# Paired two-bank PSUM tiles for side projections, output projections and attention scores, with both token tiles of a head fused in the softmax and probability scaling moved to ScalarE

A Trainium2 kernel in Tile, reviewed for correctness before it was run.

## The reference

~~~python
import math
import jax, jax.numpy as jnp
from jax import lax
import numpy as np
D_MODEL = 1024
BATCH = 1
SEQ = 256
DEPTH = 2
N_A = DEPTH // 2
N_B = DEPTH - N_A
D_FF = 2816
D_RNN = 1280
N_GATE_BLOCKS = 5
GATE_BW = D_RNN // N_GATE_BLOCKS
CONV_WIDTH = 4
LRU_C = 8.0
N_HEADS = 16
HEAD_DIM = D_MODEL // N_HEADS
DILATION_PAIRS = ((128, 1), (512, 4), (2048, 16))
N_GROUPS = len(DILATION_PAIRS)
DEEPNORM_ALPHA = float((2 * DEPTH) ** 0.25)
DEEPNORM_BETA = float((8 * DEPTH) ** -0.25)
LN_EPS = 1e-5
NEG_INF = -1e30
kernel_name = "yoco_rglru_dilated_alibi_macaron_deepnorm"
def layer_norm(x, g, b):
    xf = x.astype(jnp.float32)
    mu = jnp.mean(xf, axis=-1, keepdims=True)
    xc = xf - mu
    var = jnp.mean(xc * xc, axis=-1, keepdims=True)
    y = xc * lax.rsqrt(var + LN_EPS) * g.astype(jnp.float32) + b.astype(jnp.float32)
    return y.astype(x.dtype)
def swiglu(x, w_in, w_out):
    gate, up = jnp.split(x @ w_in, 2, axis=-1)
    return (jax.nn.silu(gate) * up) @ w_out
def causal_depthwise_conv(u, w, b):
    r = u.shape[-1]
    rhs = w.astype(u.dtype)[:, None, :]
    y = lax.conv_general_dilated(
        u, rhs, window_strides=(1,), padding=[(CONV_WIDTH - 1, 0)],
        dimension_numbers=("NWC", "WIO", "NWC"), feature_group_count=r)
    return y + b.astype(u.dtype)
def rg_lru(u, gate_w, gate_b, lam):
    uf = u.astype(jnp.float32)
    bsz, s, r = uf.shape
    ublk = uf.reshape(bsz, s, N_GATE_BLOCKS, GATE_BW)
    gates = jnp.einsum("bsnc,gncd->gbsnd", ublk, gate_w.astype(jnp.float32)).reshape(2, bsz, s, r)
    gates = gates + gate_b.astype(jnp.float32)[:, None, None, :]
    rec_gate = jax.nn.sigmoid(gates[0])
    in_gate = jax.nn.sigmoid(gates[1])
    log_a = -LRU_C * rec_gate * jax.nn.softplus(-lam.astype(jnp.float32))
    a = jnp.exp(log_a)
    b = jnp.sqrt(-jnp.expm1(2.0 * log_a)) * (in_gate * uf)
    def combine(left, right):
        a1, b1 = left
        a2, b2 = right
        return a1 * a2, a2 * b1 + b2
    _, h = lax.associative_scan(combine, (a, b), axis=1)
    return h
def rglru_block(x, w_in, conv_w, conv_b, gate_w, gate_b, lam, w_out):
    y_br, u_br = jnp.split(x @ w_in, 2, axis=-1)
    y = jax.nn.gelu(y_br)
    u = causal_depthwise_conv(u_br, conv_w, conv_b)
    h = rg_lru(u, gate_w, gate_b, lam)
    return (y * h.astype(y.dtype)) @ w_out
def alibi_slopes(n):
    return jnp.exp2(-8.0 * (jnp.arange(n, dtype=jnp.float32) + 1.0) / n)
def dilated_group(q, k, v, slopes, window, dilation):
    bsz, s, h, dh = q.shape
    reach = window // dilation
    blk = reach
    unit = dilation * blk
    s_pad = -(-s // unit) * unit
    length = s_pad // dilation
    nb = length // blk
    def to_blocks(t):
        t = jnp.pad(t, ((0, 0), (0, s_pad - s), (0, 0), (0, 0)))
        t = t.reshape(bsz, length, dilation, h, dh).transpose(0, 2, 1, 3, 4)
        return t.reshape(bsz, dilation, nb, blk, h, dh)
    def with_prev(t):
        prev = jnp.pad(t, ((0, 0), (0, 0), (1, 0), (0, 0), (0, 0), (0, 0)))[:, :, :-1]
        return jnp.concatenate([prev, t], axis=3)
    qb = to_blocks(q)
    kw = with_prev(to_blocks(k))
    vw = with_prev(to_blocks(v))
    scores = jnp.einsum("bpnqhd,bpnkhd->bpnhqk", qb, kw) * (1.0 / math.sqrt(dh))
    q_idx = jnp.arange(blk)[:, None] + blk
    k_idx = jnp.arange(2 * blk)[None, :]
    dist = q_idx - k_idx
    key_abs = jnp.arange(nb)[:, None] * blk - blk + k_idx
    valid = ((dist >= 0) & (dist <= reach))[None] & (key_abs >= 0)[:, None, :]
    bias = -slopes[:, None, None] * (dist * dilation).astype(jnp.float32)[None]
    scores = jnp.where(valid[:, None], scores + bias, NEG_INF)
    m = jnp.max(scores, axis=-1, keepdims=True)
    p = jnp.exp(scores - m)
    denom = jnp.sum(p, axis=-1, keepdims=True)
    lse = (m + jnp.log(denom))[..., 0]
    out = jnp.einsum("bpnhqk,bpnkhd->bpnqhd", p / denom, vw)
    out = out.reshape(bsz, dilation, length, h, dh).transpose(0, 2, 1, 3, 4).reshape(bsz, s_pad, h, dh)[:, :s]
    lse = lse.transpose(0, 1, 2, 4, 3).reshape(bsz, dilation, length, h).transpose(0, 2, 1, 3).reshape(bsz, s_pad, h)[:, :s]
    return out, lse
def dilated_attention(x, k, v, w_q, w_o):
    bsz, s, _ = x.shape
    q = (x @ w_q).reshape(bsz, s, N_GROUPS, N_HEADS, HEAD_DIM).astype(jnp.float32)
    slopes = alibi_slopes(N_HEADS)
    outs, lses = [], []
    for g, (window, dilation) in enumerate(DILATION_PAIRS):
        o, l = dilated_group(q[:, :, g], k, v, slopes, window, dilation)
        outs.append(o)
        lses.append(l)
    wts = jax.nn.softmax(jnp.stack(lses, axis=0), axis=0)
    out = jnp.sum(wts[..., None] * jnp.stack(outs, axis=0), axis=0)
    return out.reshape(bsz, s, N_HEADS * HEAD_DIM).astype(x.dtype) @ w_o
def setup_inputs(seed: int = 0) -> dict:
    key = jax.random.key(seed)
    ks = jax.random.split(key, 20)
    f32 = jnp.float32
    nrm = lambda k, shape, scale: jax.random.normal(k, shape, f32) * scale
    x = jax.random.normal(ks[0], (BATCH, SEQ, D_MODEL), f32)
    ln_g = 1.0 + nrm(ks[1], (DEPTH, 3, D_MODEL), 0.02)
    ln_b = nrm(ks[2], (DEPTH, 3, D_MODEL), 0.02)
    ffn_w_in = nrm(ks[3], (DEPTH, 2, D_MODEL, 2 * D_FF), D_MODEL ** -0.5)
    ffn_w_out = nrm(ks[4], (DEPTH, 2, D_FF, D_MODEL), D_FF ** -0.5 * DEEPNORM_BETA)
    rg_w_in = nrm(ks[5], (N_A, D_MODEL, 2 * D_RNN), D_MODEL ** -0.5)
    rg_conv_w = nrm(ks[6], (N_A, CONV_WIDTH, D_RNN), CONV_WIDTH ** -0.5)
    rg_conv_b = nrm(ks[7], (N_A, D_RNN), 0.02)
    rg_gate_w = nrm(ks[8], (N_A, 2, N_GATE_BLOCKS, GATE_BW, GATE_BW), GATE_BW ** -0.5)
    rg_gate_b = nrm(ks[9], (N_A, 2, D_RNN), 0.02)
    a0 = jax.random.uniform(ks[10], (N_A, D_RNN), f32, 0.9, 0.999)
    rg_lam = jnp.log(a0) - jnp.log1p(-a0)
    rg_w_out = nrm(ks[11], (N_A, D_RNN, D_MODEL), D_RNN ** -0.5 * DEEPNORM_BETA)
    kv_w = nrm(ks[12], (D_MODEL, 2 * N_HEADS * HEAD_DIM), D_MODEL ** -0.5)
    attn_w_q = nrm(ks[13], (N_B, D_MODEL, N_GROUPS * N_HEADS * HEAD_DIM), D_MODEL ** -0.5)
    attn_w_o = nrm(ks[14], (N_B, N_HEADS * HEAD_DIM, D_MODEL), (N_HEADS * HEAD_DIM) ** -0.5 * DEEPNORM_BETA)
    return {
        "x": x, "ln_g": ln_g, "ln_b": ln_b, "ffn_w_in": ffn_w_in, "ffn_w_out": ffn_w_out,
        "rg_w_in": rg_w_in, "rg_conv_w": rg_conv_w, "rg_conv_b": rg_conv_b,
        "rg_gate_w": rg_gate_w, "rg_gate_b": rg_gate_b, "rg_lam": rg_lam, "rg_w_out": rg_w_out,
        "kv_w": kv_w, "attn_w_q": attn_w_q, "attn_w_o": attn_w_o,
    }
def reference(x, ln_g, ln_b, ffn_w_in, ffn_w_out, rg_w_in, rg_conv_w, rg_conv_b,
              rg_gate_w, rg_gate_b, rg_lam, rg_w_out, kv_w, attn_w_q, attn_w_o):
    bsz, s, _ = x.shape
    k_shared = None
    v_shared = None
    for layer in range(DEPTH):
        x = layer_norm(DEEPNORM_ALPHA * x + 0.5 * swiglu(x, ffn_w_in[layer, 0], ffn_w_out[layer, 0]),
                       ln_g[layer, 0], ln_b[layer, 0])
        if layer < N_A:
            j = layer
            mix = rglru_block(x, rg_w_in[j], rg_conv_w[j], rg_conv_b[j], rg_gate_w[j],
                              rg_gate_b[j], rg_lam[j], rg_w_out[j])
        else:
            j = layer - N_A
            mix = dilated_attention(x, k_shared, v_shared, attn_w_q[j], attn_w_o[j])
        x = layer_norm(DEEPNORM_ALPHA * x + mix, ln_g[layer, 1], ln_b[layer, 1])
        x = layer_norm(DEEPNORM_ALPHA * x + 0.5 * swiglu(x, ffn_w_in[layer, 1], ffn_w_out[layer, 1]),
                       ln_g[layer, 2], ln_b[layer, 2])
        if layer == N_A - 1:
            kv = (x @ kv_w).reshape(bsz, s, 2, N_HEADS, HEAD_DIM).astype(jnp.float32)
            k_shared = kv[:, :, 0]
            v_shared = kv[:, :, 1]
    return x
_drawn_inputs = setup_inputs
def setup_inputs(seed=0):
    import zlib
    import numpy as np
    out = dict(_drawn_inputs(seed))
    spreads = {}
    factors = {'rg_conv_b': 5.807, 'rg_gate_b': 46.778}
    for name, (base, spread) in spreads.items():
        noise = np.random.default_rng([zlib.crc32(name.encode()), seed]).standard_normal(out[name].shape)
        drawn = base * np.exp(spread * noise) if base else spread * noise
        out[name] = __import__('jax').numpy.asarray(drawn.astype(out[name].dtype))
    for name, factor in factors.items():
        out[name] = (out[name] * factor).astype(out[name].dtype)
    return out
~~~

## The kernel before

This version passed the check below.

~~~python
import math
from contextlib import ExitStack, contextmanager
import concourse.bass as bass
import concourse.tile as tile
from concourse import bass_utils, mybir
from concourse.masks import make_identity
from concourse._compat import with_exitstack
F32 = mybir.dt.float32
F32R = mybir.dt.float32r
AF = mybir.ActivationFunctionType
ALU = mybir.AluOpType
P = 128
SEQ = 256
NT = SEQ // P
DM = 1024
KD = DM // P
DFF = 2816
NJ = DFF // 256
KF = DFF // P
DRNN = 1280
KR = DRNN // P
NBLK = 5
HEADS = 16
HD = 64
NG = 3
NO_SYNC = mybir.DependencyInfo(mybir.DependencyClass.NoSync, mybir.DependencyReason.DATA)
DEPTH = 2
ALPHA = float((2 * DEPTH) ** 0.25)
EPS = 1e-5
BIG = 1e30
PIECE = 2048
HALF = PIECE // 2
TAIL = 3
WBUFS = 9
WARM = 17
PRE = 2
HBUFS = 6
GELU_C = 0.044715
DILATIONS = ((128, 1), (512, 4), (2048, 16))
SLOPES = [float(2.0 ** (-8.0 * (i + 1.0) / HEADS)) for i in range(HEADS)]
@with_exitstack
def trunk_kernel(
    ctx: ExitStack,
    tc: tile.TileContext,
    x: bass.AP,
    xt: bass.AP,
    ln: bass.AP,
    w_in: bass.AP,
    w_out: bass.AP,
    rg_in: bass.AP,
    u_first: bass.AP,
    rg_gate: bass.AP,
    rg_par: bass.AP,
    rg_out: bass.AP,
    k_w: bass.AP,
    v_w: bass.AP,
    q_first: bass.AP,
    q_w: bass.AP,
    o_w: bass.AP,
    dist: bass.AP,
    q_scale: bass.AP,
    out: bass.AP,
):
    nc = tc.nc
    const = ctx.enter_context(tc.tile_pool(name="const", bufs=1))
    wts = ctx.enter_context(tc.tile_pool(name="wts", bufs=WBUFS))
    act = ctx.enter_context(tc.tile_pool(name="act", bufs=1))
    work = ctx.enter_context(tc.tile_pool(name="work", bufs=2))
    small = ctx.enter_context(tc.tile_pool(name="small", bufs=3))
    psum = ctx.enter_context(tc.tile_pool(name="psum", bufs=4, space=bass.MemoryType.PSUM))
    def f32(ap):
        return ap.bitcast(F32)
    def bank(tag="mm"):
        return psum.tile([P, 512], F32, name=tag, bufs=4 if tag == "mm" else 2)
    def mm(ps, lhsT, rhs, start, stop):
        tc.keep_in_program_order(nc.tensor.matmul(ps, lhsT=lhsT, rhs=rhs, start=start, stop=stop))
    def mm3(ps, a, b, first, last):
        (ahi, alo), (bhi, blo) = a, b
        mm(ps, ahi, bhi, first, False)
        mm(ps, ahi, blo, False, False)
        mm(ps, alo, bhi, False, last)
    def turn(ps, src):
        tc.keep_in_program_order(nc.tensor.transpose(ps, src, ident))
    def func(dst_, src, f, **kw):
        tc.keep_in_program_order(nc.scalar.activation(dst_, src, f, **kw))
    def split(hi, lo, src):
        nc.scalar.copy(hi, src)
        nc.vector.tensor_tensor(lo, src, f32(hi), ALU.subtract)
    def duo(tag, bufs, pool=act, shape=(2, SEQ)):
        hi = pool.tile([P, *shape], F32R, name=f"{tag}_hi", bufs=bufs)
        lo = pool.tile([P, *shape], F32R, name=f"{tag}_lo", bufs=bufs)
        return hi, lo
    def at(pair, *idx):
        return pair[0][(slice(None),) + idx], pair[1][(slice(None),) + idx]
    barrier = {}
    def half_piece(src, low=nc.vector, cuts=1, high=nc.scalar):
        raw = wts.tile([P, HALF], F32, name="raw", bufs=4)
        w = duo("w", WBUFS, wts, (HALF,))
        for n in range(cuts):
            c = slice(n * HALF // cuts, (n + 1) * HALF // cuts)
            nc.sync.dma_start(raw[:, c], src[:, c])
            (nc.scalar.copy if high is nc.scalar else high.tensor_copy)(w[0][:, c], raw[:, c])
            i = low.tensor_tensor(out=w[1][:, c], in0=raw[:, c], in1=f32(w[0][:, c]), op=ALU.subtract)
        if low in barrier:
            tc.add_manual_dep(i.ins, barrier[low].ins.name, NO_SYNC, reason="after the LayerNorm")
        return w
    feed, ready = [], []
    def order(src, low=(nc.vector, nc.vector), cuts=1):
        feed.extend((src[:, h * HALF:(h + 1) * HALF], e, cuts) for h, e in enumerate(low))
    def pump(n=1, low=None, high=nc.scalar):
        for _ in range(min(n, len(feed))):
            src, e, cuts = feed.pop(0)
            ready.append(half_piece(src, low or e, cuts, high))
    def take(n=2):
        pump(n - len(ready))
        w, ready[:n] = ready[:n], []
        return w
    @contextmanager
    def pinned():
        traced = nc.cur_bb.bb.instructions
        start = len(traced)
        yield
        for e in (nc.scalar, nc.vector, nc.gpsimd):
            last = None
            for i in traced[start:]:
                if i.engine == e.engine:
                    if last is not None:
                        tc.add_manual_dep(i, last.name, NO_SYNC, reason="program order")
                    last = i
    def cols(w, start, n):
        h, c = divmod(start, HALF)
        return at(w[h], slice(c, c + n))
    def tok(t):
        return slice(t * P, (t + 1) * P)
    def halves(ps):
        return ps.rearrange("p (m s) -> p m s", m=2)
    xT = [act.tile([P, KD, SEQ], F32R, name=f"xT{i}") for i in range(2)]
    ident = const.tile([P, P], F32, name="ident")
    make_identity(nc, ident)
    rise = bank("y0")
    for _ in range(WARM):
        turn(rise[:, :P], ident)
    power = const.tile([P, 1], F32, name="power")
    nc.vector.memset(power, -0.5)
    xn = [act.tile([P, DM], F32, name=f"xn{t}") for t in range(NT)]
    def load_xT(*ks):
        k = slice(ks[0], ks[-1] + 1)
        raw = xn[ks[0] // 4][:, ks[0] % 4 * SEQ:(ks[-1] % 4 + 1) * SEQ].rearrange("p (k s) -> p k s", s=SEQ)
        nc.sync.dma_start(raw, xt[:, k, :])
        split(xT[0][:, k, :], xT[1][:, k, :], raw)
    par = const.tile([P, 8 * KR], F32, name="par")
    dst = const.tile([P, NG, SEQ], F32, name="dst")
    qsc = const.tile([P, HEADS // 2], F32, name="qsc")
    sp = [const.tile([P, KR], F32, name=f"sp{i}") for i in range(2)]
    def late_loads():
        for dst_, src in ((xn[0], x[tok(0), :]), (xn[1], x[tok(1), :]), (par, rg_par), (dst, dist), (qsc, q_scale)):
            tc.keep_in_program_order(nc.sync.dma_start(dst_, src))
    def softplus_prep():
        lam = par[:, 7 * KR:8 * KR]
        tmp = work.tile([P, 5, KR], F32, name="spt", tag="hh")
        t = [tmp[:, i, :] for i in range(5)]
        nc.scalar.activation(t[0], lam, AF.Abs)
        nc.scalar.activation(t[0], t[0], AF.Exp, scale=-1.0)
        nc.vector.tensor_scalar_add(t[1], t[0], 2.0)
        nc.vector.reciprocal(t[1], t[1])
        nc.vector.tensor_mul(t[1], t[0], t[1])
        nc.vector.tensor_mul(t[2], t[1], t[1])
        nc.vector.tensor_scalar_mul(t[3], t[2], 1.0 / 19.0)
        for d in (17.0, 15.0, 13.0, 11.0, 9.0, 7.0, 5.0, 3.0):
            nc.vector.scalar_tensor_tensor(t[3], t[3], 1.0 / d, t[2], ALU.add, ALU.mult)
        nc.vector.scalar_tensor_tensor(t[3], t[3], 1.0, t[1], ALU.add, ALU.mult)
        nc.vector.tensor_scalar(t[4], lam, -1.0, 0.0, ALU.mult, ALU.max)
        nc.vector.scalar_tensor_tensor(t[4], t[3], 2.0, t[4], ALU.mult, ALU.add)
        for i, f in enumerate((4.0, -8.0)):
            nc.vector.tensor_scalar_mul(sp[i], t[4], f)
    def load_ln(i, tag="o", bufs=4):
        gb = [[act.tile([P, 512], F32, name="gb", tag=f"{tag}_{('hi', 'lo')[j]}", bufs=bufs) for j in range(2)]
              for _ in range(2)]
        for r in range(2):
            for h in range(2):
                tc.keep_in_program_order(
                    nc.sync.dma_start(gb[r][h], ln[i, r, h * 512:(h + 1) * 512].partition_broadcast(P)))
        return gb
    class Norm:
        def __init__(self, t, gb):
            self.t, self.gb = t, gb
            self.st = small.tile([P, 2, 6], F32, name="st")
        def add(self, h, y):
            z = xn[self.t][:, h * 512:(h + 1) * 512]
            nc.vector.scalar_tensor_tensor(z, z, ALPHA, y, ALU.mult, ALU.add)
            nc.vector.bn_stats(self.st[:, h, :], z)
        def scale(self, last=False):
            mv = small.tile([P, 2], F32, name="mv")
            nc.vector.bn_aggr(mv, self.st)
            rs = small.tile([P, 1], F32, name="rs")
            nc.gpsimd.tensor_scalar_add(rs, mv[:, 1:2], EPS)
            barrier[nc.gpsimd] = nc.gpsimd.tensor_tensor(out=rs, in0=rs, in1=power, op=ALU.pow)
            for h in range(2):
                c = slice(h * 512, (h + 1) * 512)
                z = xn[self.t][:, c]
                nc.vector.scalar_tensor_tensor(z, z, mv[:, 0:1], self.gb[0][h], ALU.subtract, ALU.mult)
                barrier[nc.vector] = nc.vector.scalar_tensor_tensor(z, z, rs, self.gb[1][h], ALU.mult, ALU.add)
                if last:
                    nc.sync.dma_start(out[tok(self.t), c], z)
        def turn(self, h):
            pt = bank()
            for k in range(4):
                c = (4 * h + k) * P
                turn(pt[:, k * P:(k + 1) * P], xn[self.t][:, c:c + P])
            k = slice(4 * h, 4 * h + 4)
            split(xT[0][:, k, tok(self.t)], xT[1][:, k, tok(self.t)], pt.rearrange("p (k s) -> p k s", k=4))
    class Project:
        def __init__(self, lhs, n_k):
            self.lhs, self.n_k = lhs, n_k
            self.ys = {}
        def part(self, t, i, w, hs=(0, 1)):
            for h in hs:
                if t not in self.ys:
                    self.ys[t] = [bank(f"y{t}") for _ in range(2)]
                for kk in range(2):
                    k = 2 * i + kk
                    mm3(self.ys[t][h], self.lhs(t, k), cols(w, kk * DM + h * 512, 512), k == 0, k == self.n_k - 1)
        def finish(self, seqs, gb, pumps, hook=None):
            last = not feed
            pumps = list(pumps) + 4 * [0]
            pump(pumps.pop(0))
            norms = [Norm(t, gb) for t in range(NT)]
            ends = {len(seqs[1]): 0} if len(seqs[1]) < 4 else {len(seqs[1]) - 2: 0, len(seqs[1]) - 1: 1}
            for t in range(NT):
                for n, (i, w, h) in enumerate(seqs[t], 1):
                    self.part(t, i, w, (h,))
                    if t == 1 and n in ends and not last:
                        norms[0].turn(ends[n])
                        pump(pumps.pop(0))
                    if 2 * i + 2 == self.n_k:
                        norms[t].add(h, self.ys[t][h])
                        if t == 0 and h == 0:
                            pump(pumps.pop(0))
                    if t == 0 and n == 2 and hook:
                        hook()
                norms[t].scale(last)
                if t == 0:
                    pump(pumps.pop(0))
            if len(ends) == 1 and not last:
                norms[0].turn(1)
            return norms[1].turn
        def tail(self, pieces):
            return [[(i, w, h) for h in range(2) for i, w in pieces] for _ in range(NT)]
    def natural(ps, t, w, ks=range(KD)):
        for k in ks:
            mm3(ps, at(xT, k, tok(t)), cols(w[k // 4], (k % 4) * 512, 512), k == 0, k == KD - 1)
    def channel_half(ps, w, m):
        for k in range(KD):
            mm3(ps, cols(w, k * 256 + m * P, P), at(xT, k), k == 0, k == KD - 1)
    def channels(ps, w):
        for m in range(2):
            channel_half(ps[:, m * SEQ:(m + 1) * SEQ], w, m)
    def order_ffn(idx):
        for j in range(NJ):
            for q in range(2):
                order(w_in[idx, 2 * j + q], cuts=1 if idx or j or q else 2)
            if 0 <= j - 2 < NJ - TAIL:
                order(w_out[idx, j - 2])
        for i in range(NJ - TAIL, NJ):
            order(w_out[idx, i])
    def ffn(ln_i, turn_x, ahead):
        hs = {}
        later = []
        def flush(keep=0):
            while len(later) > keep:
                later.pop(0)()
        def gate(ps, t, j):
            sg = work.tile([P, 256], F32, name="sg")
            nc.scalar.activation(sg, ps[:, :256], AF.Silu)
            hh = work.tile([P, 256], F32, name="hh")
            nc.vector.scalar_tensor_tensor(hh, ps[:, 256:], 0.5, sg, ALU.mult, ALU.mult)
            def rest():
                pt = bank()
                for m in range(2):
                    turn(pt[:, m * P:(m + 1) * P], hh[:, m * P:(m + 1) * P])
                hi, lo = at(hs[j], slice(None), tok(t))
                split(hi, lo, halves(pt[:, :256]))
            later.append(rest)
        prj = Project(lambda t, k: at(hs[k // 2], k % 2, tok(t)), KF)
        for j in range(2):
            hs[j] = duo("h", HBUFS)
        if turn_x:
            gb = load_ln(ln_i)
            w = [take() for _ in range(3)]
            opened = []
            for t in range(NT):
                ps = bank()
                natural(ps, t, w[:2])
                flush()
                gate(ps, t, 0)
                if t == 0:
                    turn_x(0)
                ps = bank()
                natural(ps, t, w[2:], range(4))
                opened.append(ps)
                if t == 0:
                    turn_x(1)
            w3 = take()
            for t in range(NT):
                natural(opened[t], t, (None, w3), range(4, 8))
                flush()
                gate(opened[t], t, 1)
        else:
            with pinned():
                ps = [bank() for _ in range(NT)]
                for q in range(4):
                    if q:
                        load_xT(2 * q, 2 * q + 1)
                    else:
                        load_xT(0)
                    w = take(1)
                    if q == 0:
                        load_xT(1)
                    for t in range(NT):
                        natural(ps[t], t, {q // 2: {q % 2: w[0]}}, range(2 * q, 2 * q + 2))
                pump(PRE)
                for t in range(NT):
                    gate(ps[t], t, 0)
                pump(4 - PRE)
        for j in range(2 if turn_x else 1, NJ):
            if j > 1:
                hs[j] = duo("h", HBUFS)
            w = [take() for _ in range(2)]
            for t in range(NT):
                ps = bank()
                natural(ps, t, w)
                flush()
                gate(ps, t, j)
            if j == 4 and not turn_x:
                late_loads()
                gb = load_ln(ln_i)
                softplus_prep()
            if 0 <= j - 2 < NJ - TAIL:
                w = take()
                for t in range(NT):
                    prj.part(t, j - 2, w)
        for i in range(NJ - 2, NJ - TAIL):
            w = take()
            for t in range(NT):
                prj.part(t, i, w)
        tail = [(i, take()) for i in range(NJ - TAIL, NJ)]
        return prj.finish(prj.tail(tail), gb, (ahead,), flush)
    def natural_both(turn_x):
        w = [take() for _ in range(2)]
        ps = [bank() for _ in range(NT)]
        natural(ps[0], 0, w, range(6))
        turn_x(0)
        pump()
        natural(ps[0], 0, w, range(6, 8))
        natural(ps[1], 1, w, range(3))
        turn_x(1)
        pump()
        natural(ps[1], 1, w, range(3, 8))
        return ps
    def natural_pair(turn_x, then):
        later = []
        for t, ps in enumerate(natural_both(turn_x)):
            tmp = act.tile([P, 512], F32, name="nat", tag="o_hi", bufs=4)
            nc.scalar.copy(tmp, ps)
            def rest(t=t, tmp=tmp):
                pt = bank()
                for m in range(4):
                    turn(pt[:, m * P:(m + 1) * P], tmp[:, m * P:(m + 1) * P])
                then(t, pt.rearrange("p (m s) -> p m s", m=4))
            later.append(rest)
        return later
    ENGINES = {"v": (nc.vector, nc.scalar), "g": (nc.gpsimd, nc.scalar),
               "V": (nc.vector, nc.vector), "G": (nc.gpsimd, nc.vector)}
    RG = """pV pv pV pG r0 u2 pv pG r1 c0 pg pG c1 l0 c2 pg pG y0 y1 e1 u3 e0 g0 pV pG l1 c3 pv z0 pV Z1 pg l2 g1 u4 H0
        g2 l3 pV h1 y2 c4 pg g3 pG h2 b0 pV pG l4 pV pV b2 g4 b1 h3 h4 pV pG a01 pV pG b34 a24 a3 q0 q12 q4 y3 m1 e2
        M0 s0 m2 F0 k0 pg E3 s12 q3 m43 F1 Z2 k1 f2 s4 z3 pg y4 E4 k2 s3 o0 pv Z4 o1 pG F4 F3 pv k34 o2 T21010""".split()
    def order_recurrent():
        both = (nc.vector, nc.gpsimd)
        for s in RG:
            if s[0] == "g":
                order(rg_gate[int(s[1])], both[:1])
            elif s[0] in "uy":
                order(rg_in[int(s[1]) + (NBLK - 2 if s[0] == "u" else 0)], both)
        for i in range(NBLK):
            order(rg_out[i], both)
    def recurrent(ln_i, turn_x):
        hs = {}
        ups, ucs, uss, yps, y2s, ys, pgs, ths, ius, aas = ({} for _ in range(10))
        def tmp(name, tag, bufs=4):
            return act.tile([P, 2, SEQ], F32, name=name, tag=tag, bufs=bufs)
        sides = []
        def side():
            sides.append(bank(f"y{len(sides) % 2}"))
            return sides[-1]
        def u_half(n, eng):
            ps = side()
            channels(ps, take())
            ups[n] = halves(ps)
        def conv(n, eng):
            uc, u = tmp("uc", "h_hi", HBUFS), ups[n]
            ucs[n] = uc
            for m in range(2):
                c = 2 * n + m
                nc.scalar.activation(uc[:, m, :], u[:, m, :], AF.Identity, bias=par[:, 4 * KR + c:4 * KR + c + 1],
                                     scale=par[:, 3 * KR + c:3 * KR + c + 1])
            for m in range(2):
                c = 2 * n + m
                for d in range(1, 4):
                    w = par[:, (3 - d) * KR + c:(3 - d) * KR + c + 1]
                    nc.vector.scalar_tensor_tensor(uc[:, m, d:], u[:, m, :SEQ - d], w, uc[:, m, d:],
                                                   ALU.mult, ALU.add)
        def conv_split(n, eng):
            uss[n] = duo("h", HBUFS)
            split(uss[n][0], uss[n][1], ucs[n])
        def y_half(n, eng):
            yps[n] = side() if n < 4 else bank()
            channels(yps[n], take())
        def cubic(n, eng):
            y = ys[n] = tmp("y", *(("o_hi", 4) if n < 4 else ("h_lo", HBUFS)))
            nc.vector.tensor_copy(y, halves(yps[n]))
            y2 = y2s[n] = work.tile([P, 2, SEQ], F32, name="y2", tag="sc1")
            nc.scalar.activation(y2, y, AF.Square)
            eng.tensor_scalar(y2, y2, GELU_C, 1.0, ALU.mult, ALU.add)
            eng.tensor_mul(y2, y2, y)
        def gelu(n, eng):
            func(y2s[n], y2s[n], AF.Sigmoid, scale=2.0 * math.sqrt(2.0 / math.pi))
            eng.tensor_mul(ys[n], ys[n], y2s[n])
        def gates(n, eng):
            w = take(1)
            pgs[n] = [bank() for _ in range(2)]
            for g, pg in enumerate(pgs[n]):
                for m in range(2):
                    for k in range(2):
                        mm3(pg[:, m * SEQ:(m + 1) * SEQ], cols(w, (g * 2 + k) * 256 + m * P, P), at(uss[n], k),
                            k == 0, k == 1)
        def gate_values(n, eng):
            th = ths[n] = tmp("th", *(("o_lo", 4) if n < 4 else ("h_lo", HBUFS)))
            iu = ius[n] = tmp("iu", "kv", 16)
            for g, dst_ in enumerate((th, iu)):
                for m in range(2):
                    c = 2 * n + m
                    func(dst_[:, m, :], pgs[n][g][:, m * SEQ:(m + 1) * SEQ], AF.Sigmoid,
                         bias=par[:, (5 + g) * KR + c:(5 + g) * KR + c + 1])
            eng.tensor_mul(iu, iu, ucs[n])
        def decay(blocks, eng):
            for n in blocks:
                aas[n] = tmp("aa", "kv", 16)
                for m in range(2):
                    c = 2 * n + m
                    func(aas[n][:, m, :], ths[n][:, m, :], AF.Exp, scale=sp[1][:, c:c + 1])
                    func(ths[n][:, m, :], ths[n][:, m, :], AF.Tanh, scale=sp[0][:, c:c + 1])
        def decay_sum(blocks, eng):
            for n in blocks:
                nc.vector.scalar_tensor_tensor(ius[n], aas[n], 1.0, ius[n], ALU.add, ALU.mult)
        def root(blocks, eng):
            for n in blocks:
                func(ths[n], ths[n], AF.Sqrt)
        def root_scale(blocks, eng):
            for n in blocks:
                eng.tensor_mul(ius[n], ius[n], ths[n])
        def scan(blocks, eng):
            for n in blocks:
                for m in range(2):
                    nc.vector.tensor_tensor_scan(ths[n][:, m, :], aas[n][:, m, :], ius[n][:, m, :], 0.0,
                                                 ALU.mult, ALU.add)
        def finish(blocks, eng):
            for n in blocks:
                eng.tensor_mul(ys[n], ys[n], ths[n])
        def finish_split(blocks, eng):
            for n in blocks:
                hs[n] = kv_duo()
                split(hs[n][0], hs[n][1], ys[n])
        for n in range(2):
            ups[n] = work.tile([P, 2, SEQ], F32, name="up", tag="sc1")
        def first(t, pt):
            for n in range(2):
                nc.scalar.copy(ups[n][:, :, tok(t)], pt[:, 2 * n:2 * n + 2, :])
        rest = natural_pair(turn_x, first)
        prj = gb = None
        def out_part(i, eng):
            nonlocal prj, gb
            if prj is None:
                gb = load_ln(ln_i, "h", HBUFS)
                prj = Project(lambda t, k: at(hs[k // 2], k % 2, tok(t)), KR)
            w = take()
            for t in range(NT):
                prj.part(t, i, w)
        one = {"u": u_half, "c": conv, "l": conv_split, "y": y_half, "e": cubic, "z": gelu, "g": gates,
               "h": gate_values, "o": out_part, "r": lambda t, eng: rest[t]()}
        some = {"b": decay, "a": decay_sum, "q": root, "m": root_scale, "s": scan, "f": finish, "k": finish_split}
        for s in RG:
            if s[0] == "p":
                pump(1, *ENGINES[s[1]])
            elif s[0] == "T":
                pumps = [int(c) for c in s[1:]]
            else:
                kind, eng = s[0].lower(), nc.gpsimd if s[0].islower() else nc.vector
                if kind in some:
                    some[kind]([int(c) for c in s[1:]], eng)
                else:
                    one[kind](int(s[1:]), eng)
        tail = prj.tail([(i, take()) for i in range(NBLK - 2, NBLK)])
        return prj.finish(tail, gb, pumps)
    def kv_duo():
        return [act.tile([P, 2, SEQ], F32R, name="kv", bufs=16) for _ in range(2)]
    ATTENTION = """pG pV v0 r0 pG U2 Q2 r1 v1 pG U5 Q5 S0 U6 pg M0 pg pG E0 N0 U7 S1 M1 Q6 Q7 P0 E1 N1 b2 pg S2 U8 C0 M2 O0 U9
        D0 P1 S3 E2 M3 Q8 U10 C1 N2 O1 Q9 E3 D1 N3 U11 P2 Q10 pg pg b3 S4 C2 O2 M4 Q11 E4 U12 S5 D2 N4 P3 pg C3 Q12
        U13 pg O3 M5 P4 Q13 E5 U14 N5 pG Q14 S6 C4 M6 U15 D3 a4 pv P5 O4 E6 S7 Q15 C5 D4 M7 pg O5 U16 E7 N6 U17 P6
        N7 D5 pg a5 Q17 S8 C6 M8 P7 Q16 O6 E8 N8 U18 C7 S9 Q18 O7 D6 pg P8 U19 M9 pg pG S10 E9 D7 N9 Q19 U20 C8 M10
        P9 Q20 S11 C9 U21 O8 E10 M11 N10 O9 pg b6 pg pv D8 U22 E11 Q21 Q22 P10 C10 U23 N11 S12 D9 b7 Q23 M12 pg E12
        O10 S13 N12 J0 P11 C11 M13 D10 J4 O11 P12 E13 N13 D11 pg C12 S14 J1 pg M14 J5 pg O12 S15 E14 N14 P13 J8 D12
        C13 M15 O13 E15 N15 P14 C14 J9 J2 D13 pG O14 P15 D14 J3 C15 pv O15 J7 J6 D15 T20100""".split()
    COPIERS = {"b": nc.gpsimd, "a": nc.scalar, "v": nc.vector}
    ATTENTION_TAIL = ((3, 0), (3, 1)), ((2, 0), (3, 0), (2, 1), (3, 1))
    def keys_values(turn_x):
        ks, vs = [], []
        def keep(ps):
            v = kv_duo()
            split(v[0], v[1], halves(ps))
            vs.append([a.rearrange("p m s -> p (m s)") for a in v])
        for ps in natural_both(turn_x):
            keep(ps)
        w = [take() for _ in range(2)]
        for t in range(NT):
            ps = bank()
            natural(ps, t, w)
            keep(ps)
        for j in range(4):
            ps = bank()
            channels(ps, take())
            kt = kv_duo()
            split(kt[0], kt[1], halves(ps))
            ks.append(kt)
        return ks, vs
    def attention(kv, ln_i, turn_x):
        ks, vs = kv
        qs = [[None] * NG for _ in range(HEADS // 2)]
        kd, banks, scs, mns, prs, pts, ps_, pos_, ws = ({} for _ in range(9))
        os_ = [None] * 4
        def slot(n):
            return act.tile([P, 2, SEQ], F32R, name="q", tag=("h_hi", "h_lo")[n % 2], bufs=HBUFS)
        def q_split(q, c, src, p):
            nc.scalar.activation(q[:, 0, c], src, AF.Identity, scale=qsc[:, p:p + 1])
            nc.vector.scalar_tensor_tensor(q[:, 1, c], src, qsc[:, p:p + 1], f32(q[:, 0, c]), ALU.mult, ALU.subtract)
        def query(u):
            p, g = divmod(u, NG)
            w, = take(1)
            qs[p][g] = slot(g)
            banks["q", u] = bank()[:, :SEQ]
            for k in range(KD):
                mm3(banks["q", u], at(w, slice(k * P, (k + 1) * P)), at(xT, k), k == 0, k == KD - 1)
        def query_split(u):
            p, g = divmod(u, NG)
            q_split(qs[p][g], slice(0, SEQ), banks.pop(("q", u)), p)
        def blocks(p, eng):
            kd[p] = slot(1).rearrange("p i (e s) -> p i e s", e=2)
            for e in range(2):
                r = slice(HD * e, HD * e + HD)
                nc.gpsimd.memset(f32(kd[p][r, :, 1 - e, :]), 0.0)
                for i, k in enumerate(ks[p // 2]):
                    (eng.copy if eng is nc.scalar else eng.tensor_copy)(kd[p][r, i, e, :], k[r, p % 2, :P])
        def score(h):
            p, e = divmod(h, 2)
            r = slice(HD * e, HD * e + HD)
            tag = ("y0" if h < 12 else "mm")
            if e == 0:
                near, far = banks[p, "near"], banks[p, "far"] = bank(tag), bank(tag)
                k = [kd[p][:, i].rearrange("p e s -> p (e s)") for i in range(2)]
                for g in range(NG):
                    q = [qs[p][g][:, i, tok(0)] for i in range(2)]
                    mm3((near[:, g * SEQ:(g + 1) * SEQ] if g < 2 else far[:, SEQ:]), q, k, True, True)
            far = banks[p, "far"] if e == 0 else bank("y1")
            banks[h] = bank("y1"), far
            for g in range(NG):
                q = [qs[p][g][r, i, tok(1)] for i in range(2)]
                k = [a[r, p % 2, :] for a in ks[p // 2]]
                mm3((banks[h][0][:, g * SEQ:(g + 1) * SEQ] if g < 2 else far[:, :SEQ]), q, k, True, True)
        def least(h):
            p, e = divmod(h, 2)
            near, far = banks[p, "near"], banks[p, "far"]
            main, rest_ = banks.pop(h)
            for t in range(NT):
                nk = (t + 1) * P
                sc = scs[h, t] = work.tile([P, NG, nk], F32, name=f"sc{t}")
                mn = mns[h, t] = small.tile([P, 2], F32, name="mn")
                if t == 0:
                    ins = near.rearrange("p (g e s) -> p g e s", g=2, e=2)[:, :, e, :], \
                        far[:, SEQ + e * P:SEQ + (e + 1) * P].rearrange("p (g k) -> p g k", g=1)
                else:
                    ins = main.rearrange("p (g k) -> p g k", g=2), rest_[:, :SEQ].rearrange("p (g k) -> p g k", g=1)
                for b, (gc, ps) in enumerate(zip((slice(0, 2), slice(2, 3)), ins)):
                    nc.vector.tensor_tensor_reduce(
                        out=sc[:, gc, :], in0=ps, in1=dst[:, gc, SEQ - nk:], scale=SLOPES[h],
                        scalar=mn[:, 0:1] if b else BIG, op0=ALU.add, op1=ALU.min, accum_out=mn[:, b:b + 1])
        def exps(h):
            for t in range(NT):
                prs[h, t] = work.tile([P, SEQ], F32, name=("sg", "hh")[t]), small.tile([P, 1], F32, name="den")
                nc.scalar.activation(scs[h, t], scs[h, t], AF.Exp, bias=mns[h, t][:, 1:2], scale=-1.0,
                                     accum_out=prs[h, t][1])
        def normal(h):
            for t in range(NT):
                (pr, den), sc = prs[h, t], scs.pop((h, t))
                pr = pr[:, :(t + 1) * P]
                rd = small.tile([P, 1], F32, name="rd")
                nc.vector.reciprocal(rd, den)
                nc.vector.tensor_tensor(pr, sc[:, 0, :], sc[:, 1, :], ALU.add)
                nc.vector.tensor_tensor(pr, pr, sc[:, 2, :], ALU.add)
                nc.vector.tensor_scalar_mul(pr, pr, rd)
        def turn_p(h):
            pt = pts[h] = bank()
            turn(pt[:, 0:P], prs[h, 0][0][:, 0:P])
            turn(pt[:, P:2 * P], prs[h, 1][0][:, 0:P])
            turn(pt[:, 2 * P:3 * P], prs[h, 1][0][:, P:2 * P])
        def split_p(h):
            p = ps_[h] = duo("p", 2, work, (3 * P,))
            split(p[0], p[1], pts.pop(h)[:, :3 * P])
        def out_rows(h):
            mt, p = h // 2, ps_.pop(h)
            po = pos_[h] = bank()
            c = slice((mt % 4) * P, (mt % 4 + 1) * P)
            mm3(po[:, 0:SEQ], at(vs[2 * (mt // 4)], c), at(p, slice(0, SEQ)), True, False)
            mm3(po[:, P:SEQ], at(vs[2 * (mt // 4) + 1], c), at(p, slice(SEQ, 3 * P)), False, True)
        def out_split(h):
            mt, r = h // 2, slice(64 * (h % 2), 64 * (h % 2) + 64)
            if h % 4 == 0:
                os_[h // 4] = duo("o", 4)
            o = os_[h // 4]
            split(o[0][r, mt % 2, :], o[1][r, mt % 2, :], pos_.pop(h)[r, 0:SEQ])
        prj = None
        def project(i):
            nonlocal prj
            if prj is None:
                prj = Project(lambda t, k: at(os_[k // 2], k % 2, tok(t)), KD)
            i, t, h = i // 4, i // 2 % 2, i % 2
            if i not in ws:
                ws[i] = take()
            prj.part(t, i, ws[i], (h,))
        def first(t, pt):
            for p in range(2):
                for g in range(2):
                    if qs[p][g] is None:
                        qs[p][g] = slot(g)
                    q_split(qs[p][g], tok(t), pt[:, 2 * g + p, :], p)
        ops = {"r": lambda t: rest[t](), "U": query, "Q": query_split, "S": score, "M": least, "E": exps, "N": normal,
               "P": turn_p, "C": split_p, "O": out_rows, "D": out_split, "J": project}
        rest = natural_pair(turn_x, first)
        for s in ATTENTION:
            if s[0] == "p":
                pump(1, *ENGINES[s[1]])
            elif s[0] == "T":
                pumps = [int(c) for c in s[1:]]
            elif s[0] in COPIERS:
                blocks(int(s[1:]), COPIERS[s[0]])
            else:
                ops[s[0]](int(s[1:]))
        gb = load_ln(ln_i, "h", HBUFS)
        for i in range(4):
            if i not in ws:
                ws[i] = take()
        return prj.finish([[(i, ws[i], h) for i, h in tail] for tail in ATTENTION_TAIL], gb, pumps)
    pool2 = (nc.gpsimd, nc.gpsimd)
    order_ffn(0)
    order(u_first[0])
    order(u_first[1])
    order_recurrent()
    order_ffn(1)
    for i in range(4):
        order(v_w[i])
    for j in range(4):
        order(k_w[j])
    order_ffn(2)
    order(q_first[0])
    order(q_first[1])
    for i in range(10):
        order(q_w[i], pool2)
    for i in range(4):
        order(o_w[i], pool2)
    order_ffn(3)
    turn_x = ffn(0, None, 4)
    with pinned():
        turn_x = recurrent(1, turn_x)
    turn_x = ffn(2, turn_x, 4)
    kv = keys_values(turn_x)
    pump(6)
    turn_x = ffn(3, lambda h: None, 4)
    with pinned():
        turn_x = attention(kv, 4, turn_x)
    ffn(5, turn_x, 0)
def kernel(**inputs):
    import numpy as np
    import concourse.bacc as _bacc
    import concourse.tile as _tile
    from concourse import mybir as _mybir
    from concourse.bass_utils import run_bass_kernel_spmd as _run
    a = {k: np.asarray(v) for k, v in inputs.items()}
    def rows2(w):
        return w.reshape(-1, 2, P, DM).transpose(0, 2, 1, 3).reshape(-1, P, PIECE)
    def cols256(w):
        return w.reshape(KD, P, -1, 256).transpose(2, 1, 0, 3).reshape(-1, P, PIECE)
    def cols512(w):
        return w.reshape(2, 4, P, -1, 512).transpose(3, 0, 2, 1, 4).reshape(-1, P, PIECE)
    def per_channel(v):
        return v.reshape(-1, KR, P).transpose(2, 0, 1).reshape(P, -1)
    x = a["x"].reshape(SEQ, DM)
    rg_in = a["rg_w_in"].reshape(DM, 2 * DRNN)
    w_in = a["ffn_w_in"].reshape(4, 2, 4, P, 2, NJ, 256).transpose(0, 5, 1, 3, 2, 4, 6)
    w_out = a["ffn_w_out"].reshape(4, KF // 2, 2, P, DM).transpose(0, 1, 3, 2, 4)
    gate = a["rg_gate_w"].reshape(2, NBLK, 2, P, 256).transpose(1, 3, 0, 2, 4)
    par = np.concatenate(
        [per_channel(a[n].reshape(-1, DRNN)) for n in ("rg_conv_w", "rg_conv_b", "rg_gate_b", "rg_lam")], axis=1)
    kvw = a["kv_w"]
    q_w = a["attn_w_q"].reshape(KD, P, NG, HEADS // 2, P).transpose(3, 2, 1, 0, 4)
    q_first = q_w[:2, :2].transpose(3, 2, 1, 0, 4).reshape(DM, 512)
    q_rest = np.concatenate([q_w[:2, 2], q_w[2:].reshape(-1, P, KD, P)])
    d = np.arange(P, SEQ)[:, None] - np.arange(SEQ)[None, :]
    cols = []
    for win, dil in DILATIONS:
        ok = (d >= 0) & (d <= win) & (d % dil == 0)
        cols.append(np.where(ok, d, BIG).astype(np.float32))
    dist = np.stack(cols, axis=1)
    slope = np.repeat(np.array(SLOPES).reshape(-1, 2), HD, axis=1).T
    q_scale = (-0.125 / slope).astype(np.float32)
    arrays = {
        "x": x,
        "xt": x.T.reshape(KD, P, SEQ).transpose(1, 0, 2),
        "ln": np.stack([a["ln_g"].reshape(6, DM), a["ln_b"].reshape(6, DM)], axis=1),
        "w_in": w_in.reshape(4, 2 * NJ, P, PIECE),
        "w_out": w_out.reshape(4, KF // 2, P, PIECE),
        "rg_in": cols256(np.concatenate([rg_in[:, :DRNN], rg_in[:, DRNN + 512:]], axis=1)),
        "u_first": cols512(rg_in[:, DRNN:DRNN + 512]),
        "rg_gate": gate.reshape(NBLK, P, 1024),
        "rg_par": par,
        "rg_out": rows2(a["rg_w_out"].reshape(DRNN, DM)),
        "k_w": cols256(kvw[:, :DM]),
        "v_w": cols512(kvw[:, DM:]),
        "q_first": cols512(q_first),
        "q_w": q_rest.reshape(-1, 2, P, HALF).transpose(0, 2, 1, 3).reshape(-1, P, PIECE),
        "o_w": rows2(a["attn_w_o"].reshape(DM, DM)),
        "dist": dist,
        "q_scale": q_scale,
    }
    nc = _bacc.Bacc("TRN2", target_bir_lowering=False, num_devices=1)
    maps, args = {}, []
    for name, v in arrays.items():
        v = np.ascontiguousarray(v)
        maps[f"in_{name}_dram"] = v
        args.append(nc.dram_tensor(f"in_{name}_dram", v.shape, _mybir.dt.from_np(v.dtype), kind="ExternalInput").ap())
    args.append(nc.dram_tensor("out_0_dram", (SEQ, DM), _mybir.dt.float32, kind="ExternalOutput").ap())
    with _tile.TileContext(nc) as tc:
        trunk_kernel(tc, *args)
    r = _run(nc, [maps], core_ids=[0])
    return r.results[0]["out_0_dram"].reshape(1, SEQ, DM)
~~~

## The change

The change replaces the `y0`/`y1` single-bank PSUM tags by a `yy` tag of two-bank tiles. The three dilation groups of a head's scores then lie side by side and one reduction reads them all. Both token tiles of a head share one `sc`, `mn`, `den` and `rd` tile, so VectorE issues fewer small instructions, and a new step `L` puts the scaling by the reciprocal on ScalarE. Heads 12 to 15 place their scores in `mm` banks, sharing half banks through a `spare` entry, so that the output projection can take the `yy` tiles. Weight splitting during attention moves from GpSimd to VectorE and ScalarE.

~~~diff
--- before.py
+++ after.py
@@ -69,10 +69,12 @@
     small = ctx.enter_context(tc.tile_pool(name="small", bufs=3))
     psum = ctx.enter_context(tc.tile_pool(name="psum", bufs=4, space=bass.MemoryType.PSUM))
     def f32(ap):
         return ap.bitcast(F32)
-    def bank(tag="mm"):
-        return psum.tile([P, 512], F32, name=tag, bufs=4 if tag == "mm" else 2)
+    def bank():
+        return psum.tile([P, 512], F32, name="mm", bufs=4)
+    def two_banks():
+        return psum.tile([P, 1024], F32, name="yy", bufs=2)
     def mm(ps, lhsT, rhs, start, stop):
         tc.keep_in_program_order(nc.tensor.matmul(ps, lhsT=lhsT, rhs=rhs, start=start, stop=stop))
     def mm3(ps, a, b, first, last):
         (ahi, alo), (bhi, blo) = a, b
@@ -136,9 +138,9 @@
         return ps.rearrange("p (m s) -> p m s", m=2)
     xT = [act.tile([P, KD, SEQ], F32R, name=f"xT{i}") for i in range(2)]
     ident = const.tile([P, P], F32, name="ident")
     make_identity(nc, ident)
-    rise = bank("y0")
+    rise = two_banks()
     for _ in range(WARM):
         turn(rise[:, :P], ident)
     power = const.tile([P, 1], F32, name="power")
     nc.vector.memset(power, -0.5)
@@ -215,9 +217,10 @@
             self.ys = {}
         def part(self, t, i, w, hs=(0, 1)):
             for h in hs:
                 if t not in self.ys:
-                    self.ys[t] = [bank(f"y{t}") for _ in range(2)]
+                    yy = two_banks()
+                    self.ys[t] = [yy[:, h_ * 512:(h_ + 1) * 512] for h_ in range(2)]
                 for kk in range(2):
                     k = 2 * i + kk
                     mm3(self.ys[t][h], self.lhs(t, k), cols(w, kk * DM + h * 512, 512), k == 0, k == self.n_k - 1)
         def finish(self, seqs, gb, pumps, hook=None):
@@ -389,10 +392,11 @@
         def tmp(name, tag, bufs=4):
             return act.tile([P, 2, SEQ], F32, name=name, tag=tag, bufs=bufs)
         sides = []
         def side():
-            sides.append(bank(f"y{len(sides) % 2}"))
-            return sides[-1]
+            n = len(sides) % 2
+            sides.append(sides[-1] if n else two_banks())
+            return sides[-1][:, n * 512:(n + 1) * 512]
         def u_half(n, eng):
             ps = side()
             channels(ps, take())
             ups[n] = halves(ps)
@@ -417,9 +421,9 @@
             channels(yps[n], take())
         def cubic(n, eng):
             y = ys[n] = tmp("y", *(("o_hi", 4) if n < 4 else ("h_lo", HBUFS)))
             nc.vector.tensor_copy(y, halves(yps[n]))
-            y2 = y2s[n] = work.tile([P, 2, SEQ], F32, name="y2", tag="sc1")
+            y2 = y2s[n] = work.tile([P, 2, SEQ], F32, name="y2", tag="sc")
             nc.scalar.activation(y2, y, AF.Square)
             eng.tensor_scalar(y2, y2, GELU_C, 1.0, ALU.mult, ALU.add)
             eng.tensor_mul(y2, y2, y)
         def gelu(n, eng):
@@ -470,9 +474,9 @@
             for n in blocks:
                 hs[n] = kv_duo()
                 split(hs[n][0], hs[n][1], ys[n])
         for n in range(2):
-            ups[n] = work.tile([P, 2, SEQ], F32, name="up", tag="sc1")
+            ups[n] = work.tile([P, 2, SEQ], F32, name="up", tag="sc")
         def first(t, pt):
             for n in range(2):
                 nc.scalar.copy(ups[n][:, :, tok(t)], pt[:, 2 * n:2 * n + 2, :])
         rest = natural_pair(turn_x, first)
@@ -502,15 +506,15 @@
         tail = prj.tail([(i, take()) for i in range(NBLK - 2, NBLK)])
         return prj.finish(tail, gb, pumps)
     def kv_duo():
         return [act.tile([P, 2, SEQ], F32R, name="kv", bufs=16) for _ in range(2)]
-    ATTENTION = """pG pV v0 r0 pG U2 Q2 r1 v1 pG U5 Q5 S0 U6 pg M0 pg pG E0 N0 U7 S1 M1 Q6 Q7 P0 E1 N1 b2 pg S2 U8 C0 M2 O0 U9
-        D0 P1 S3 E2 M3 Q8 U10 C1 N2 O1 Q9 E3 D1 N3 U11 P2 Q10 pg pg b3 S4 C2 O2 M4 Q11 E4 U12 S5 D2 N4 P3 pg C3 Q12
-        U13 pg O3 M5 P4 Q13 E5 U14 N5 pG Q14 S6 C4 M6 U15 D3 a4 pv P5 O4 E6 S7 Q15 C5 D4 M7 pg O5 U16 E7 N6 U17 P6
-        N7 D5 pg a5 Q17 S8 C6 M8 P7 Q16 O6 E8 N8 U18 C7 S9 Q18 O7 D6 pg P8 U19 M9 pg pG S10 E9 D7 N9 Q19 U20 C8 M10
-        P9 Q20 S11 C9 U21 O8 E10 M11 N10 O9 pg b6 pg pv D8 U22 E11 Q21 Q22 P10 C10 U23 N11 S12 D9 b7 Q23 M12 pg E12
-        O10 S13 N12 J0 P11 C11 M13 D10 J4 O11 P12 E13 N13 D11 pg C12 S14 J1 pg M14 J5 pg O12 S15 E14 N14 P13 J8 D12
-        C13 M15 O13 E15 N15 P14 C14 J9 J2 D13 pG O14 P15 D14 J3 C15 pv O15 J7 J6 D15 T20100""".split()
+    ATTENTION = """pv pV v0 r0 pv U2 Q2 r1 v1 pv U5 Q5 S0 U6 pv M0 pv pv E0 N0 L0 U7 S1 M1 Q6 Q7 P0 E1 N1 L1 a2 pv S2 U8 C0 M2 O0 U9
+        D0 P1 S3 E2 M3 Q8 U10 C1 N2 L2 O1 Q9 E3 D1 N3 L3 U11 P2 Q10 pv pv a3 S4 C2 O2 M4 Q11 E4 U12 S5 D2 N4 L4 P3 pv C3 Q12
+        U13 pv O3 M5 P4 Q13 E5 U14 N5 L5 pv Q14 S6 C4 M6 U15 D3 a4 pv P5 O4 E6 S7 Q15 C5 D4 M7 pv O5 U16 E7 N6 L6 U17 P6
+        N7 L7 D5 pv a5 Q17 S8 C6 M8 P7 Q16 O6 E8 N8 L8 U18 C7 S9 Q18 O7 D6 pv P8 U19 M9 pv pv S10 E9 D7 N9 L9 Q19 U20 C8 M10
+        P9 Q20 S11 C9 U21 O8 E10 M11 N10 L10 O9 pv a6 pv pv D8 U22 E11 Q21 Q22 P10 C10 U23 N11 L11 S12 D9 a7 Q23 M12 pv E12
+        O10 S13 N12 L12 J0 P11 C11 M13 D10 J4 O11 P12 E13 N13 L13 D11 pv C12 S14 J1 pv M14 J5 pv O12 S15 E14 N14 L14 P13 J8 D12
+        C13 M15 O13 E15 N15 L15 P14 C14 J9 J2 D13 pv O14 P15 D14 J3 C15 pv O15 J7 J6 D15 T20100""".split()
     COPIERS = {"b": nc.gpsimd, "a": nc.scalar, "v": nc.vector}
     ATTENTION_TAIL = ((3, 0), (3, 1)), ((2, 0), (3, 0), (2, 1), (3, 1))
     def keys_values(turn_x):
         ks, vs = [], []
@@ -561,57 +565,70 @@
                     (eng.copy if eng is nc.scalar else eng.tensor_copy)(kd[p][r, i, e, :], k[r, p % 2, :P])
         def score(h):
             p, e = divmod(h, 2)
             r = slice(HD * e, HD * e + HD)
-            tag = ("y0" if h < 12 else "mm")
+            def places():
+                if h < 12:
+                    a = two_banks()
+                    return [a[:, g * SEQ:(g + 1) * SEQ] for g in range(NG)], [(slice(0, NG), a[:, :NG * SEQ])]
+                a, b = bank(), banks.pop("spare", None)
+                if b is None:
+                    b = bank()
+                    banks["spare"] = b[:, SEQ:]
+                return [a[:, :SEQ], a[:, SEQ:], b[:, :SEQ]], [(slice(0, 2), a), (slice(2, 3), b[:, :SEQ])]
             if e == 0:
-                near, far = banks[p, "near"], banks[p, "far"] = bank(tag), bank(tag)
+                to, banks[p, "first"] = places()
                 k = [kd[p][:, i].rearrange("p e s -> p (e s)") for i in range(2)]
                 for g in range(NG):
                     q = [qs[p][g][:, i, tok(0)] for i in range(2)]
-                    mm3((near[:, g * SEQ:(g + 1) * SEQ] if g < 2 else far[:, SEQ:]), q, k, True, True)
-            far = banks[p, "far"] if e == 0 else bank("y1")
-            banks[h] = bank("y1"), far
+                    mm3(to[g], q, k, True, True)
+            to, banks[h] = places()
             for g in range(NG):
                 q = [qs[p][g][r, i, tok(1)] for i in range(2)]
                 k = [a[r, p % 2, :] for a in ks[p // 2]]
-                mm3((banks[h][0][:, g * SEQ:(g + 1) * SEQ] if g < 2 else far[:, :SEQ]), q, k, True, True)
+                mm3(to[g], q, k, True, True)
         def least(h):
             p, e = divmod(h, 2)
-            near, far = banks[p, "near"], banks[p, "far"]
-            main, rest_ = banks.pop(h)
+            sc = scs[h] = work.tile([P, NG, P + SEQ], F32, name="sc")
+            mn = mns[h] = small.tile([P, NT, 2], F32, name="mn")
             for t in range(NT):
                 nk = (t + 1) * P
-                sc = scs[h, t] = work.tile([P, NG, nk], F32, name=f"sc{t}")
-                mn = mns[h, t] = small.tile([P, 2], F32, name="mn")
-                if t == 0:
-                    ins = near.rearrange("p (g e s) -> p g e s", g=2, e=2)[:, :, e, :], \
-                        far[:, SEQ + e * P:SEQ + (e + 1) * P].rearrange("p (g k) -> p g k", g=1)
-                else:
-                    ins = main.rearrange("p (g k) -> p g k", g=2), rest_[:, :SEQ].rearrange("p (g k) -> p g k", g=1)
-                for b, (gc, ps) in enumerate(zip((slice(0, 2), slice(2, 3)), ins)):
+                c = slice(0, P) if t == 0 else slice(P, P + SEQ)
+                parts = banks[p, "first"] if t == 0 else banks.pop(h)
+                for b, (gc, ps) in enumerate(parts):
+                    if t == 0:
+                        ps = ps.rearrange("p (g e s) -> p g e s", e=2, s=P)[:, :, e, :]
+                    else:
+                        ps = ps.rearrange("p (g k) -> p g k", k=SEQ)
                     nc.vector.tensor_tensor_reduce(
-                        out=sc[:, gc, :], in0=ps, in1=dst[:, gc, SEQ - nk:], scale=SLOPES[h],
-                        scalar=mn[:, 0:1] if b else BIG, op0=ALU.add, op1=ALU.min, accum_out=mn[:, b:b + 1])
+                        out=sc[:, gc, c], in0=ps, in1=dst[:, gc, SEQ - nk:], scale=SLOPES[h],
+                        scalar=mn[:, t, 0:1] if b else BIG, op0=ALU.add, op1=ALU.min,
+                        accum_out=mn[:, t, (0 if b < len(parts) - 1 else 1):][:, 0:1])
         def exps(h):
-            for t in range(NT):
-                prs[h, t] = work.tile([P, SEQ], F32, name=("sg", "hh")[t]), small.tile([P, 1], F32, name="den")
-                nc.scalar.activation(scs[h, t], scs[h, t], AF.Exp, bias=mns[h, t][:, 1:2], scale=-1.0,
-                                     accum_out=prs[h, t][1])
+            den = prs[h] = small.tile([P, NT], F32, name="den")
+            for t in range(NT):
+                c = slice(0, P) if t == 0 else slice(P, P + SEQ)
+                nc.scalar.activation(scs[h][:, :, c], scs[h][:, :, c], AF.Exp, bias=mns[h][:, t, 1:2], scale=-1.0,
+                                     accum_out=den[:, t:t + 1])
         def normal(h):
-            for t in range(NT):
-                (pr, den), sc = prs[h, t], scs.pop((h, t))
-                pr = pr[:, :(t + 1) * P]
-                rd = small.tile([P, 1], F32, name="rd")
-                nc.vector.reciprocal(rd, den)
-                nc.vector.tensor_tensor(pr, sc[:, 0, :], sc[:, 1, :], ALU.add)
-                nc.vector.tensor_tensor(pr, pr, sc[:, 2, :], ALU.add)
-                nc.vector.tensor_scalar_mul(pr, pr, rd)
+            sc, den = scs[h], prs[h]
+            rd = small.tile([P, NT], F32, name="rd")
+            nc.vector.reciprocal(rd, den)
+            nc.vector.tensor_tensor(sc[:, 0, :], sc[:, 0, :], sc[:, 1, :], ALU.add)
+            nc.vector.tensor_tensor(sc[:, 0, :], sc[:, 0, :], sc[:, 2, :], ALU.add)
+            prs[h] = rd
+        def scaled(h):
+            sc, rd = scs.pop(h), prs[h]
+            pr = prs[h] = [work.tile([P, SEQ], F32, name=n_) for n_ in ("sg", "hh")]
+            for t in range(NT):
+                c = slice(0, P) if t == 0 else slice(P, P + SEQ)
+                nc.scalar.activation(pr[t][:, :(t + 1) * P], sc[:, 0, c], AF.Copy, scale=rd[:, t:t + 1])
         def turn_p(h):
             pt = pts[h] = bank()
-            turn(pt[:, 0:P], prs[h, 0][0][:, 0:P])
-            turn(pt[:, P:2 * P], prs[h, 1][0][:, 0:P])
-            turn(pt[:, 2 * P:3 * P], prs[h, 1][0][:, P:2 * P])
+            pr = prs.pop(h)
+            turn(pt[:, 0:P], pr[0][:, 0:P])
+            turn(pt[:, P:2 * P], pr[1][:, 0:P])
+            turn(pt[:, 2 * P:3 * P], pr[1][:, P:2 * P])
         def split_p(h):
             p = ps_[h] = duo("p", 2, work, (3 * P,))
             split(p[0], p[1], pts.pop(h)[:, :3 * P])
         def out_rows(h):
@@ -640,9 +657,9 @@
                 for g in range(2):
                     if qs[p][g] is None:
                         qs[p][g] = slot(g)
                     q_split(qs[p][g], tok(t), pt[:, 2 * g + p, :], p)
-        ops = {"r": lambda t: rest[t](), "U": query, "Q": query_split, "S": score, "M": least, "E": exps, "N": normal,
+        ops = {"r": lambda t: rest[t](), "U": query, "Q": query_split, "S": score, "M": least, "E": exps, "N": normal, "L": scaled,
                "P": turn_p, "C": split_p, "O": out_rows, "D": out_split, "J": project}
         rest = natural_pair(turn_x, first)
         for s in ATTENTION:
             if s[0] == "p":
@@ -657,9 +674,8 @@
         for i in range(4):
             if i not in ws:
                 ws[i] = take()
         return prj.finish([[(i, ws[i], h) for i, h in tail] for tail in ATTENTION_TAIL], gb, pumps)
-    pool2 = (nc.gpsimd, nc.gpsimd)
     order_ffn(0)
     order(u_first[0])
     order(u_first[1])
     order_recurrent()
@@ -671,11 +687,11 @@
     order_ffn(2)
     order(q_first[0])
     order(q_first[1])
     for i in range(10):
-        order(q_w[i], pool2)
+        order(q_w[i])
     for i in range(4):
-        order(o_w[i], pool2)
+        order(o_w[i])
     order_ffn(3)
     turn_x = ffn(0, None, 4)
     with pinned():
         turn_x = recurrent(1, turn_x)
~~~

## The check

The check is the build for the chip, then a run in the instruction-level simulator with its race detector on. The run must end, and the outputs must be finite and agree with the reference within bounds. The ways it can end:

A. it passes
B. a data race: two accesses to the same memory (SBUF, PSUM or DRAM) that nothing orders, a PSUM bank conflict among them
C. a semaphore race: a wait that different increments can meet, or an increment or clear that is not ordered with a wait and can change what the wait sees
D. deadlock or hang: instructions wait on each other for ever, whether the build finds the cycle, the simulator stops, or the run times out
E. NaN or inf turns up in an output or on the way
F. wrong values: finite, but they differ from the reference by more than the check allows
G. a read of memory that was never written or still holds another tile's data, or an access out of bounds
H. the build refuses the kernel: no space, an operand or instruction that the hardware rules do not allow, or a check of the builder such as low-precision accumulation
I. the chip stops the program with an error

## The review, before the run

**PSUM size.** `mm` has 4 one-bank slots and `yy` has 2 two-bank slots, 8 banks in all. Each matmul output lies inside one bank. Safe.

**`yy` in the recurrent block.** The side pairs are (u2,y0), (y1,u3), (u4,y2) and (y3). `u4` needs `c2` and `e0`, and `y3` needs `e1` and `c3`; all of these come earlier in `RG`. Safe.

**`yy` for heads 0–11.** A pair holds `first` and one main tile. The order S(2p), M(2p), S(2p+1), M(2p+1) holds for every pair, so two slots suffice. `J0` follows `M11`. Safe.

**`sc`, `sg`, `hh`.** Two slots each. L(h) precedes M(h+2) and P(h) precedes L(h+2) everywhere. `mn`, `den` and `rd` have three slots. SBUF use of `sc` is 2×4608 bytes, the same as `sc0` plus `sc1` before. Safe.

**Indices and numerics.** With one part, `accum_out` goes to column 1. With two parts it goes to column 0 and then column 1, with column 0 as the second seed. `exps` reads column 1. The sum over three groups, the reciprocal and the scale are unchanged in meaning. Safe.

**Half-bank sharing.** Each score group ends before the next `start` in its bank, and Tile orders accesses to one bank of one tile. Safe from races.

**`mm` for heads 12–15.** This place deserves the least trust. Main scores used to go to `y1`; now `a, b = bank(), banks.pop("spare", None)` draws them from `mm` too, with 4 slots. Inside `pinned()`, ScalarE and VectorE keep trace order. PE keeps program order through `keep_in_program_order`.

- S12 takes `first` a and b, then main a, with b's upper half as the spare. O9 and U23 are still live, which makes five. D9 frees O9 and does not depend on S12, so this one resolves.
- By S13, D9, Q23 and M12 have freed O9, U23 and main12. The order is `O10 S13 N12 L12 J0 P11 C11 M13 D10`.
- Live after O10 are first-a and first-b (M13 still reads them for t = 0) and O10 (D10 reads it). The spare was consumed by main12, so S13 calls `bank()` twice. Its a takes the fourth slot and its b is a fifth tile.
- A slot can come only from M13 (first-a, first-b) or D10 (O10). On VectorE both follow C11's subtraction; on ScalarE D10's copy follows C11's copy.
- C11 reads `pts[11]`, which P11 writes. P11 follows S13 on PE and needs an `mm` slot behind S13's b.
- So S13's third score group waits for M13 or D10, these wait for C11, C11 waits for P11, and P11 waits for S13. Nothing outside the cycle releases a bank.

The former version had near, far, O10 and P11 at this point, exactly four, because head 13 used `y1`. The schedule string gained only `L12` here; D10 and C11 did not move.

A second instance follows in `O12 S15 E14 N14 L14 P13 J8 D12 C13 M15`. At S15, first14-a, the bank of head 13's b (now carrying first14's third group), main14's b (shared with main15) and main15's a fill all four slots once D12 frees O12. All four wait for M15. P13 needs a slot before C13, and C13 precedes M15 on VectorE.

**Other doubts.** `AF.Copy` with a per-partition scale and a VectorE read across two banks look legal. The weight pieces moved to VectorE add waits to its pinned order, which can only tighten the schedule.

The likely outcome is that the build finds no schedulable instruction that can get a slot.

A 7%, B 1%, C 1%, D 84%, E 1%, F 1%, G 1%, H 4%, I 0%

Forecast: D

## The result

The version deadlocked.

~~~text
DeadlockException: Deadlock detected!
Tile raw_3049 (needed by I-3052, InstDMACopy from kernel.py::103) is waiting for a slot of tag 'raw' (without tag= or offset=, a tile's tag is its name) of pool 'wts' (bufs=4); all of that tag's slots are held by raw_2834, raw_2987, raw_2993, raw_3043.
Tile w_hi_2835 (needed by I-2838, InstTensorCopy from kernel.py::104) is waiting for a slot of tag 'w_hi' (without tag= or offset=, a tile's tag is its name) of pool 'wts' (bufs=9); all of that tag's slots are held by w_hi_2461, w_hi_2549, w_hi_2580, w_hi_2681, w_hi_2713, w_hi_2721, w_hi_2759, w_hi_2765, w_hi_2787.
If the tiles on a line above must be live at the same time, raise bufs= for their tag or give some of them another tag.
  line 765, in kernel: with _tile.TileContext(nc) as tc:
~~~

## Why

The message does not name `mm` or `yy`. Its tile numbers place the stall in the recurrent block's `finish`, well before attention.

**Place.** One piece uses six numbers: raw, hi, lo, DMA, copy, subtract. This fits `raw_2834`, `w_hi_2835` and I-2838. Take six off each gap between the listed `w_hi` tiles. What remains is 82, 25, 95, 26, 2, 32, 0, 16 and 42.

That is what `RG` traces from the last `pG` before `b34` onwards. For example, `y4 E4 k2 s3 o0` is 49+6+4+2+34 = 95. The closing 42 is parts 12, add 2, `scale` 9, parts 12 and `norms[0].turn(0)` 7.

So `w_hi_2835` belongs to the pump of one that the fourth digit of `T21010` puts after `norms[0].turn(0)`, at n == 2 of t == 1.

**Slots.** Four `u_first` pieces, two from `natural_both` and 26 `RG` pumps make `w_hi_2461` the 32nd of the block's 35 pieces. The nine holders are therefore both halves of `rg_out` 3 and 4, and five pieces of the next FFN. No matmul reads those five before `ffn(2)`. Each `rg_out[3]` half is last read by part (3, h=1) of t == 1, at n == 3.

**Cycle, in code order.**
1. The pump's ScalarE copy needs a slot. The pump's VectorE subtract needs that copy.
2. `norms[1].add(0, …)` follows, reading the first half of t == 1's output tile. `pinned()` puts it behind the subtract.
3. Part (3, h=1) of t == 1 follows, writing the second half. It would free the `rg_out[3]` slots.

The copy waits for step 3. Steps 1 and 2 alone do not block step 3. The change supplies a link with `self.ys[t] = [yy[:, h_ * 512:(h_ + 1) * 512] for h_ in range(2)]`. Both halves are now one tile, so a write to the second half, traced after a read of the first, can be ordered behind that read. Then 3 waits for 2, 2 for 1, and 1 for 3. The old code used two tiles per t, so the copy waited harmlessly for step 3.

The raw line is a consequence. 2840 + 147 = 2987, so `raw_2987` and `raw_2993` are `w3 = take()` of `ffn(2)`. Another 44 leads to `raw_3043` and `raw_3049`, the first take for j == 2. The raws behind the stalled copy cannot be released, so 3049 finds none free.

**Not involved.** The schedule change in `ATTENTION`, the step `L`, the merged `sc`/`mn`/`den` tiles, the removal of `pool2` and the score placement all lie later. The `sc1` to `sc` renaming keeps two slots and is not named.

**Repair (not run).** Turn `T21010` into `T21001`. The pump then follows part (3, h=1) and `norms[1].add(0)`, so the slot can come free first. `ffn(2)` still finds six pieces ready. This removes the cycle rather than hiding it. Separate tiles for the two halves would also do, but the eight PSUM banks are taken.

**Not settled.** The message does not print the edge between read and write. Tracking by bank alone would give none, since the halves are different banks. The edge is inferred. The output tiles' layout is the relevant change here, no PSUM slot is reported as awaited, and this edge closes the cycle. The review's `mm` shortage at S13 lies later and was not reached, so the repair above may not make the whole kernel build.

## On a chip

Nothing would run on a chip, because the exception is raised while the `TileContext` is closed and no program comes out. The hardware does not need this order: the Trainium skill's page "PSUM — Partial Sum Buffer" reports that a read and a write in different banks run clean together.

## The review in hindsight

The letter was right, but the run does not support the cause given. The review rested on "So S13's third score group waits for M13 or D10", a shortage of `mm`. The message names only `raw` and `w_hi`, and their numbers put the stall in the recurrent block's `finish`. The S13 count is not refuted; the build stopped before it.

The fault was passed over in "**`yy` in the recurrent block.** … Safe." That check counted slots for the side projections only. It did not trace `Project`, whose two outputs per t had become slices of one tile, and it did not ask what a shared tile adds to the order of reads and writes.

The weight slots were never counted either. Four halves of `rg_out` plus five FFN pieces fill all nine, and the next pump is traced between `turn(0)` and `norms[1].add(0)`. That count could be made from `RG`, `T21010` and `finish`. It would have pointed at the place, though the exact ordering rule between the halves could not be read from the code with certainty.

## What to carry to other kernels

When separate tiles are merged into one, check more than the slot count. Suppose that a write to one part waits for an earlier read of another part, and look for a cycle with any pinned engine order. Do this first where a prefetch is traced when its ring is already full: count the held slots, find the instruction that frees the oldest, and see whether it now depends on anything behind the prefetch. After a deadlock report, use the gaps between tile numbers to find the place before trusting a forecast.
